# Early load of part of one expert's up matrix into the idle hT buffer, with the router's scratch moved into the front region

A Trainium2 kernel in raw Bass, reviewed for correctness before it was run.

## The reference

~~~python
import jax, jax.numpy as jnp
from jax import lax
import numpy as np
D_MODEL = 1024
BATCH = 1
SEQ = 256
DEPTH = 1
DEC_BATCH = 8
DEC_SEQ = 1
PAST_LEN = 1024
PAGE_SIZE = 128
POOL_WINDOWS = (2, 4, 8, 16)
N_POOL_GROUPS = len(POOL_WINDOWS)
POOL_GROUP_DIM = D_MODEL // 8
D_POOL = N_POOL_GROUPS * POOL_GROUP_DIM
POOL_STATE_LEN = max(POOL_WINDOWS) - 1
HEAD_DIM = 64
N_HEADS = D_MODEL // 128
D_ATT = N_HEADS * HEAD_DIM
Q_BLOCK = 128
FORGET_BIAS_INIT = 3.0
N_BRANCHES = 2
D_IN = D_POOL + 3 * D_ATT + N_HEADS + N_BRANCHES * D_MODEL
N_EXPERT_GROUPS = 4
EXPERTS_PER_GROUP = 8
N_EXPERTS = N_EXPERT_GROUPS * EXPERTS_PER_GROUP
TOP_K_IN_GROUP = 2
D_EXPERT = D_MODEL // 2
RMS_EPS = 1e-6
kernel_name = 'hybrid_pool_fox_hmoe_step'
def rmsnorm(x, g):
    xf = x.astype(jnp.float32)
    y = xf * lax.rsqrt(jnp.mean(xf * xf, axis=-1, keepdims=True) + RMS_EPS)
    return (y * g.astype(jnp.float32)).astype(x.dtype)
def split_projection(h, w_in, b_forget):
    z = h @ w_in
    o1 = D_POOL
    o2 = o1 + D_ATT
    o3 = o2 + D_ATT
    o4 = o3 + D_ATT
    o5 = o4 + N_HEADS
    u, q, k, v, f_logit, g_logit = jnp.split(z, [o1, o2, o3, o4, o5], axis=-1)
    head_shape = z.shape[:-1] + (N_HEADS, HEAD_DIM)
    logf = jax.nn.log_sigmoid((f_logit + b_forget).astype(jnp.float32))
    gates = g_logit.reshape(z.shape[:-1] + (N_BRANCHES, D_MODEL))
    return u, q.reshape(head_shape), k.reshape(head_shape), v.reshape(head_shape), logf, gates
def pool_mixer(u, prefix, start_pos, w_pool, pool_scale):
    B, T, _ = u.shape
    P = POOL_STATE_LEN
    ext = jnp.concatenate([prefix.astype(u.dtype), u], axis=1)
    cs = jnp.cumsum(ext.astype(jnp.float32), axis=1)
    cs = jnp.pad(cs, ((0, 0), (1, 0), (0, 0)))
    pos = start_pos + jnp.arange(T)
    uf = u.astype(jnp.float32)
    outs = []
    for g, w in enumerate(POOL_WINDOWS):
        lo, hi = g * POOL_GROUP_DIM, (g + 1) * POOL_GROUP_DIM
        win_sum = cs[:, P + 1:P + 1 + T, lo:hi] - cs[:, P + 1 - w:P + 1 - w + T, lo:hi]
        count = jnp.minimum(pos + 1, w).astype(jnp.float32)
        outs.append(win_sum / count[None, :, None] - uf[..., lo:hi])
    pooled = jnp.stack(outs, axis=2)
    mixed = jnp.einsum('btgc,gcd->btgd', pooled, w_pool.astype(jnp.float32)).reshape(B, T, D_POOL)
    mixed = mixed * pool_scale.astype(jnp.float32)
    return mixed.astype(u.dtype), ext[:, -P:]
def fox_block(q, c_q, q_pos, k, v, c_k, k_pos):
    s = jnp.einsum('bqhd,bkhd->bhqk', q.astype(jnp.float32), k.astype(jnp.float32)) * (HEAD_DIM ** -0.5)
    bias = jnp.transpose(c_q, (0, 2, 1))[:, :, :, None] - jnp.transpose(c_k, (0, 2, 1))[:, :, None, :]
    mask = k_pos[None, :] <= q_pos[:, None]
    s = jnp.where(mask[None, None], s + bias, -jnp.inf)
    p = jax.nn.softmax(s, axis=-1)
    return jnp.einsum('bhqk,bkhd->bqhd', p, v.astype(jnp.float32)).astype(v.dtype)
def fox_prompt(q, k, v, logf):
    B, T, H, Dh = q.shape
    c = jnp.cumsum(logf, axis=1)
    pos = jnp.arange(T)
    nb = T // Q_BLOCK
    qb = q.reshape(B, nb, Q_BLOCK, H, Dh).swapaxes(0, 1)
    cb = c.reshape(B, nb, Q_BLOCK, H).swapaxes(0, 1)
    pb = pos.reshape(nb, Q_BLOCK)
    out = lax.map(lambda a: fox_block(a[0], a[1], a[2], k, v, c, pos), (qb, cb, pb))
    return out.swapaxes(0, 1).reshape(B, T, H, Dh)
def fox_sample(q, k, v, logf, cache_k, cache_v, cache_logf, page_table):
    DB, T, H, Dh = q.shape
    past = page_table.shape[1] * PAGE_SIZE
    k_past = cache_k[page_table].reshape(DB, past, H, Dh)
    v_past = cache_v[page_table].reshape(DB, past, H, Dh)
    lf_past = cache_logf[page_table].reshape(DB, past, H)
    k_all = jnp.concatenate([k_past, k.astype(k_past.dtype)], axis=1)
    v_all = jnp.concatenate([v_past, v.astype(v_past.dtype)], axis=1)
    lf_all = jnp.concatenate([lf_past.astype(jnp.float32), logf], axis=1)
    c = jnp.cumsum(lf_all, axis=1)
    k_pos = jnp.arange(past + T)
    q_pos = past + jnp.arange(T)
    return fox_block(q, c[:, past:], q_pos, k_all, v_all, c, k_pos)
def merge_branches(pool_out, att_out, gate_logits, w_up_pool, w_up_att, w_out):
    B, T = pool_out.shape[:2]
    gates = jax.nn.sigmoid(gate_logits.astype(jnp.float32))
    y = gates[..., 0, :] * (pool_out @ w_up_pool).astype(jnp.float32) \
        + gates[..., 1, :] * (att_out.reshape(B, T, D_ATT) @ w_up_att).astype(jnp.float32)
    return y.astype(pool_out.dtype) @ w_out
def hier_moe(h, w_rg, b_rg, w_re, b_re, w_gate, w_up, w_down):
    B, T, D = h.shape
    N = B * T
    xf = h.reshape(N, D)
    gl = (xf @ w_rg).astype(jnp.float32) + b_rg.astype(jnp.float32)
    gprob = jax.nn.softmax(gl, axis=-1)
    g_idx = jnp.argmax(gl, axis=-1)
    g_w = jnp.take_along_axis(gprob, g_idx[:, None], axis=1)[:, 0]
    el = jnp.einsum('nd,gde->nge', xf, w_re).astype(jnp.float32) + b_re.astype(jnp.float32)
    el_sel = jnp.take_along_axis(el, g_idx[:, None, None], axis=1)[:, 0]
    top_v, top_i = lax.top_k(el_sel, TOP_K_IN_GROUP)
    top_w = jax.nn.softmax(top_v, axis=-1)
    within = jnp.sum(top_w[..., None] * jax.nn.one_hot(top_i, EXPERTS_PER_GROUP, dtype=jnp.float32), axis=1)
    gate = (g_w[:, None, None] * jax.nn.one_hot(g_idx, N_EXPERT_GROUPS, dtype=jnp.float32)[:, :, None]
            * within[:, None, :]).reshape(N, N_EXPERTS)
    def expert_step(acc, p):
        w1, w3, w2, ge = p
        hdn = jax.nn.silu(xf @ w1) * (xf @ w3)
        return acc + ge[:, None] * (hdn @ w2).astype(jnp.float32), None
    acc, _ = lax.scan(expert_step, jnp.zeros((N, D), jnp.float32), (w_gate, w_up, w_down, gate.T))
    return acc.astype(h.dtype).reshape(B, T, D)
def setup_inputs(seed: int = 0) -> dict:
    key = jax.random.key(seed)
    ks = jax.random.split(key, 24)
    n_pages = PAST_LEN // PAGE_SIZE
    n_used = DEC_BATCH * n_pages
    n_phys = n_used + max(n_used // 4, 1)
    nrm = jax.random.normal
    f32 = jnp.float32
    page_table = jax.random.permutation(ks[5], n_phys)[:n_used].reshape(DEC_BATCH, n_pages).astype(jnp.int32)
    return {
        'x_prompt': nrm(ks[0], (BATCH, SEQ, D_MODEL), f32),
        'x_sample': nrm(ks[1], (DEC_BATCH, DEC_SEQ, D_MODEL), f32),
        'cache_k': nrm(ks[2], (DEPTH, n_phys, PAGE_SIZE, N_HEADS, HEAD_DIM), f32),
        'cache_v': nrm(ks[3], (DEPTH, n_phys, PAGE_SIZE, N_HEADS, HEAD_DIM), f32),
        'cache_logf': jax.nn.log_sigmoid(FORGET_BIAS_INIT + 0.5 * nrm(ks[4], (DEPTH, n_phys, PAGE_SIZE, N_HEADS), f32)),
        'state_pool': nrm(ks[6], (DEPTH, DEC_BATCH, POOL_STATE_LEN, D_POOL), f32),
        'page_table': page_table,
        'norm_mix': 1.0 + 0.02 * nrm(ks[7], (DEPTH, D_MODEL), f32),
        'w_in': nrm(ks[8], (DEPTH, D_MODEL, D_IN), f32) * D_MODEL ** -0.5,
        'b_forget': FORGET_BIAS_INIT + 0.1 * nrm(ks[9], (DEPTH, N_HEADS), f32),
        'w_pool': nrm(ks[10], (DEPTH, N_POOL_GROUPS, POOL_GROUP_DIM, POOL_GROUP_DIM), f32) * POOL_GROUP_DIM ** -0.5,
        'pool_scale': 1.0 + 0.1 * nrm(ks[11], (DEPTH, D_POOL), f32),
        'w_up_pool': nrm(ks[12], (DEPTH, D_POOL, D_MODEL), f32) * D_POOL ** -0.5,
        'w_up_att': nrm(ks[13], (DEPTH, D_ATT, D_MODEL), f32) * D_ATT ** -0.5,
        'w_out': nrm(ks[14], (DEPTH, D_MODEL, D_MODEL), f32) * D_MODEL ** -0.5,
        'norm_ffn': 1.0 + 0.02 * nrm(ks[15], (DEPTH, D_MODEL), f32),
        'w_router_group': nrm(ks[16], (DEPTH, D_MODEL, N_EXPERT_GROUPS), f32) * D_MODEL ** -0.5,
        'b_router_group': 0.01 * nrm(ks[17], (DEPTH, N_EXPERT_GROUPS), f32),
        'w_router_expert': nrm(ks[18], (DEPTH, N_EXPERT_GROUPS, D_MODEL, EXPERTS_PER_GROUP), f32) * D_MODEL ** -0.5,
        'b_router_expert': 0.01 * nrm(ks[19], (DEPTH, N_EXPERT_GROUPS, EXPERTS_PER_GROUP), f32),
        'w_gate': nrm(ks[20], (DEPTH, N_EXPERTS, D_MODEL, D_EXPERT), f32) * D_MODEL ** -0.5,
        'w_up': nrm(ks[21], (DEPTH, N_EXPERTS, D_MODEL, D_EXPERT), f32) * D_MODEL ** -0.5,
        'w_down': nrm(ks[22], (DEPTH, N_EXPERTS, D_EXPERT, D_MODEL), f32) * D_EXPERT ** -0.5,
        'norm_final': 1.0 + 0.02 * nrm(ks[23], (D_MODEL,), f32),
    }
def reference(x_prompt, x_sample, cache_k, cache_v, cache_logf, state_pool, page_table,
              norm_mix, w_in, b_forget, w_pool, pool_scale, w_up_pool, w_up_att, w_out,
              norm_ffn, w_router_group, b_router_group, w_router_expert, b_router_expert,
              w_gate, w_up, w_down, norm_final):
    xp, xs = x_prompt, x_sample
    past = page_table.shape[1] * PAGE_SIZE
    kp_l, vp_l, lfp_l, poolp_l = [], [], [], []
    ks_l, vs_l, lfs_l, pools_l = [], [], [], []
    for l in range(DEPTH):
        h = rmsnorm(xp, norm_mix[l])
        u, q, k, v, logf, gl = split_projection(h, w_in[l], b_forget[l])
        zero_prefix = jnp.zeros((u.shape[0], POOL_STATE_LEN, D_POOL), u.dtype)
        pool_out, pool_new = pool_mixer(u, zero_prefix, 0, w_pool[l], pool_scale[l])
        att = fox_prompt(q, k, v, logf)
        xp = xp + merge_branches(pool_out, att, gl, w_up_pool[l], w_up_att[l], w_out[l])
        xp = xp + hier_moe(rmsnorm(xp, norm_ffn[l]), w_router_group[l], b_router_group[l],
                           w_router_expert[l], b_router_expert[l], w_gate[l], w_up[l], w_down[l])
        kp_l.append(k); vp_l.append(v); lfp_l.append(logf); poolp_l.append(pool_new)
        h = rmsnorm(xs, norm_mix[l])
        u, q, k, v, logf, gl = split_projection(h, w_in[l], b_forget[l])
        pool_out, pool_new = pool_mixer(u, state_pool[l], past, w_pool[l], pool_scale[l])
        att = fox_sample(q, k, v, logf, cache_k[l], cache_v[l], cache_logf[l], page_table)
        xs = xs + merge_branches(pool_out, att, gl, w_up_pool[l], w_up_att[l], w_out[l])
        xs = xs + hier_moe(rmsnorm(xs, norm_ffn[l]), w_router_group[l], b_router_group[l],
                           w_router_expert[l], b_router_expert[l], w_gate[l], w_up[l], w_down[l])
        ks_l.append(k); vs_l.append(v); lfs_l.append(logf); pools_l.append(pool_new)
    y_prompt = rmsnorm(xp, norm_final)
    y_sample = rmsnorm(xs, norm_final)
    return (y_prompt, y_sample,
            jnp.stack(kp_l), jnp.stack(vp_l), jnp.stack(lfp_l), jnp.stack(poolp_l),
            jnp.stack(ks_l), jnp.stack(vs_l), jnp.stack(lfs_l), jnp.stack(pools_l))
_drawn_inputs = setup_inputs
def setup_inputs(seed=0):
    import zlib
    import numpy as np
    out = dict(_drawn_inputs(seed))
    spreads = {}
    factors = {'cache_logf': 6.797,
     'b_router_group': 15.108,
     'b_router_expert': 13.207,
     'norm_final': 24.45,
     'norm_mix': 2.864,
     'norm_ffn': 3.51}
    for name, (base, spread) in spreads.items():
        noise = np.random.default_rng([zlib.crc32(name.encode()), seed]).standard_normal(out[name].shape)
        drawn = base * np.exp(spread * noise) if base else spread * noise
        out[name] = __import__('jax').numpy.asarray(drawn.astype(out[name].dtype))
    for name, factor in factors.items():
        out[name] = (out[name] * factor).astype(out[name].dtype)
    return out
~~~

## The kernel before

This version passed the check below.

Parts that the change does not touch are left out, as marked.

~~~python
import numpy as np
import concourse.bass as bass
from concourse import mybir
from contextlib import ExitStack
F32 = mybir.dt.float32
I32 = mybir.dt.int32
ALU = mybir.AluOpType
ACT = mybir.ActivationFunctionType
AX = mybir.AxisListType
P = 128
D = 1024
DK = D // P
SEQ = 256
PB = SEQ // P
NS = 8
TOK = SEQ + NS
TPAD = SEQ + 32
HEADS, HD = 8, 64
DC = HEADS * HD
CC = DC // P
PAGES = 8
NPHYS = 80
RUNS = 16
RLEN = P // RUNS
WINDOWS = (2, 4, 8, 16)
PLEN = 15
PAD = 16
F2 = 64 + 8
GROUPS, PER_GROUP = 4, 8
EXPERTS = GROUPS * PER_GROUP
FE = 512
FC = FE // P
EPS = 1e-6
QSCALE = HD ** -0.5
BIG = 1e30
C_U, C_Q, C_K, C_V = 0, 1, 2, 3
W_FORGET = 4 * DC
W_GATE = W_FORGET + HEADS
NT = 2 * DK
GPS = DC // P
CAP = 32
RANKS = 288
MAXOVER = 2 * TOK // CAP
QUART = D // 4
SROW = SEQ + 4 * CAP
SLOT = 4096
RING = 9
NSLOT = RING + 1
DEPTH = 3
FRONT = 6
LAST = EXPERTS - 1
ORDER = [(e, m) for e in range(LAST - 1) for m in range(3)] + [(LAST - 1, 0), (LAST - 1, 1), (LAST, 0), (LAST, 1), (LAST - 1, 2), (LAST, 2)]
def constants():
    s, t = np.arange(P)[:, None], np.arange(P)[None, :]
    p = np.arange(P)
    pick = np.zeros((P, P))
    pick[:PAGES] = np.arange(PAGES)[:, None] == t // RUNS
    sum8 = np.zeros((P, F2))
    for g in range(4):
        sum8[32 * g:32 * g + NS, 0:NS] = np.eye(NS)
        sum8[32 * g:32 * g + NS, 64:F2] = np.eye(NS)
    early = {
        "ident": np.eye(P),
        "row": p[:, None] % RUNS * 1.0,
        "pick": pick,
        "sum8": sum8,
# ... lines 67 to 69 left out
    late = {
# ... lines 71 to 73 left out
        "first": np.tile(np.arange(EXPERTS, 0, -1.0), (P, 1)),
        "block": np.tile(np.arange(1, 9) * float(CAP), (P, 1)),
# ... lines 76 to 85 left out
def moe_constants():
    p = np.arange(P)
    token_at = np.concatenate([np.tile(np.arange(SEQ) * 1.0, (P, 1)), np.full((P, 4 * CAP), -1.0)], 1)
    for g in range(4):
        token_at[g * CAP:(g + 1) * CAP, SEQ + g * CAP:SEQ + g * CAP + NS] = SEQ + np.arange(NS)
    return {
        "rank": np.tile(np.arange(1, RANKS + 1) * 1.0, (P, 1)),
# ... lines 93 to 101 left out
def build(nc, t):
# ... lines 103 to 105 left out
    with ctx:
        def sb(name, shape, dt=F32):
            return ctx.enter_context(nc.sbuf_tensor(name, shape, dt))
        def sem(name):
            return ctx.enter_context(nc.semaphore(name))
# ... lines 111 to 126 left out
        C = {n: cpa[:, a:b].rearrange("p (g n) -> p g n", g=CC) for n, (a, b) in cp.items()}
# ... lines 128 to 138 left out
        E = {n: cea[:, a:b] for n, (a, b) in ce.items()}
        L = {n: cla[:, a:b] for n, (a, b) in cl.items()}
# ... lines 141 to 165 left out
        NFRONT = 7150
# ... lines 167 to 195 left out
        scs = carve(NS * 9 * HEADS).rearrange("p (b j n) -> p b j n", b=NS, j=9)
        m1 = carve(NS * HEADS).rearrange("p (b n) -> p b n", b=NS)
        dg = carve(NS * HEADS)[0:NS * HEADS]
        mk = carve(DC)
        f_ln = mk[0:F2, 0:TOK]
        sums = carve(NS * HEADS).rearrange("p (b n) -> p b n", b=NS)
        dens, pnew = m1, scs[:, :, PAGES]
        spread_p = front[:, 0:NS * PAGES * 32 + 24]
        pvals = front[:, 0:NS * PAGES * 32].rearrange("p (b j w) -> p b j w", b=NS, j=PAGES)[:, :, :, 24:]
        sqout = mixedT.rearrange("p c n -> p (c n)")[:, 0:D]
        sqout2 = x9[:, 3 * D:4 * D]
        h2 = carve(3 * D, 0).rearrange("p (b n) -> p b n", b=3)
        xg = carve(QUART)
        xgT = carve(QUART).rearrange("p (c g s) -> p c g s", c=2, g=4)
        sel = carve(2 * 3 * CAP).rearrange("p (i b n) -> p i b n", i=2, b=3)
        back = carve(2 * SROW).rearrange("p (i n) -> p i n", i=2)
        gu = carve(QUART)
        sg = carve(P).rearrange("p (c g s) -> p c g s", c=2, g=2)
        hE = carve(P).rearrange("p (c g s) -> p c g s", c=2, g=2)
        hLast = xg[:, 0:P].rearrange("p (c g s) -> p c g s", c=2, g=2)
        ysb = carve(2 * QUART).rearrange("p (i n) -> p i n", i=2)
        cma = carve(nm)
        M = {n: cma[:, a:b] for n, (a, b) in cm.items()}
        wE = carve(3 * EXPERTS).rearrange("p (b n) -> p b n", b=3)
        rankp = carve(3 * EXPERTS).rearrange("p (b n) -> p b n", b=3)
        tabs = carve(2 * EXPERTS)
        pw = carve(3 * 2).rearrange("p (b i) -> p b i", b=3)
        tab2 = carve(2)
        normq = carve(QUART)
        yq = carve(QUART)
        wts = carve(6).rearrange("p (c b) -> p c b", c=2)
        hTf = hT[:].rearrange("p k n -> p (k n)")
        used = [0]
        def temp(n):
            used[0] += n
            assert used[0] <= DK * TPAD
            return hTf[:, used[0] - n:used[0]]
        lg = temp(3 * 36).rearrange("p (b n) -> p b n", b=3)
        ra, e1, e2, rr = (temp(3 * 32).rearrange("p (b n) -> p b n", b=3) for _ in range(4))
        em8, first8, top8, ra8 = (temp(3 * 8).rearrange("p (b n) -> p b n", b=3) for _ in range(4))
        cs, over, ones8 = blocks[:], wf[:].rearrange("p k n -> p (k n)"), L["mask"]
        r_gm, r_m1, r_m2, r_top, r_gs, r_ts, tex = (temp(3).unsqueeze(2) for _ in range(7))
        r_oh, r_t4, gex = (temp(3 * GROUPS).rearrange("p (b n) -> p b n", b=3) for _ in range(3))
        rank = temp(6).rearrange("p (b c) -> p b c", b=3)
        selS = temp(3 * 2 * CAP).rearrange("p (b c s) -> p b c s", b=3, c=2)
        lst = temp(1)
        selE = part[:, 0:3 * 2 * 2 * EXPERTS].rearrange("p (b c i e) -> p b c i e", b=3, c=2, i=2)
        normf = temp(D)
        blkI = sb("blkI", [1, 1 + 2 * MAXOVER], I32)
        psum = ctx.enter_context(nc.psum_tensor("bank", [P, 8 * 512], F32))
        bank = [psum[:, i * 512:(i + 1) * 512] for i in range(8)]
        BIG0, BIG1, PART, SUM, QB, CHAIN, SCORES, TR = range(8)
        PAIR, PAIRT = (SCORES, QB), (TR, SUM)
        XBANK = (BIG0, BIG1, SCORES, TR)
        RAWX = (PART, SUM, QB, CHAIN)
        GATHER, GATEUP, TDOWN, SACC, ACC = BIG0, PART, SUM, BIG1, QB
        acc = psum[:, ACC * 512:(ACC + 4) * 512].rearrange("p (q b n) -> p q b n", q=4, b=2)
        filled = [sem(f"bank{i}_filled") for i in range(8)]
        taken = [sem(f"bank{i}_taken") for i in range(8)]
        qd = nc.dram_tensor("q_scratch", [NS, DC], F32).ap()
        def proj(c):
            return [("proj", CC * c + n) for n in range(CC)]
        def keys(b):
            return [("keys", 4 * b + n) for n in range(4)]
        U, Q, K, V = (proj(c) for c in (C_U, C_Q, C_K, C_V))
        PLAN = Q[:2] + [("forget", 0)] + Q[2:3] + [("fsum", 0)] + Q[3:] + [("pages", 0)] + U[:1] + [("nat", C_Q)] + U[1:3] + [("forgetT", 0)] + U[3:] + [("bias", 0)] + keys(0)[:2]
        PLAN += K[:1] + keys(0)[2:3] + [("nat", C_U), ("psum", 0), ("psum", 1)] + K[1:2] + keys(0)[3:] + [("pool", 0), ("psum", 2)] + K[2:3] + keys(1)[:2] + K[3:] + keys(1)[2:] + [("psum", 3)]
        PLAN += V[:1] + [("nat", C_K), ("sprod", 0)] + keys(2)[:2] + V[1:2] + keys(2)[2:] + V[2:3] + [("snew", 0), ("scores", 0)] + keys(3)[:1] + V[3:] + [("smax", 0)]
        BESIDE = {0: [("nat", C_V), ("hnorm", 0)], 1: [("pT", 0)], 2: [("scores", 1), ("pv", 0)], 3: [("smax", 1)], 4: [("hnorm", 1)], 5: [("pT", 1), ("mix", 0), ("mix", 1)],
                  6: [("scores", 2), ("pv", 1), ("mix", 2), ("mix", 3)], 7: [("smax", 2)], 8: [("hnorm", 2), ("scores", 3)], 9: [("pT", 2)], 10: [("pv", 2), ("smax", 3)], 11: [("hnorm", 3)],
                  12: [("pT", 3), ("pv", 3)]}
        KEYS_AT = (13, 14, 16, 18, 19, 20, 22, 24, 26, 27, 28, 30, 31, 32)
# ... lines 268 to 274 left out
        WHO = ((C_U, C_U), (C_Q, C_K), (C_Q, C_K), (C_V, C_V))
# ... lines 276 to 283 left out
        STREAM = sorted(uses, key=lambda item: PLAN.index(uses[item][0]))
        last_step, where, before = [-1] * FRONT, {}, {}
        for item in STREAM:
            q = last_step.index(min(last_step))
            before[item] = [i for i in where if where[i] == q][-1:]
            where[item], last_step[q] = q, PLAN.index(uses[item][1])
        loaded, slot_count, page_count = {}, [0] * NSLOT, [0] * NSLOT
        for item in STREAM:
            counts = page_count if item[0] in "KV" else slot_count
            counts[where[item]] += 16
            loaded[item] = counts[where[item]]
        SLOT_BASE = list(slot_count)
        last_step += [PLAN.index(("pv", CC - 1)), PLAN.index(("merge", DK - 1)), PLAN.index(("merge", DK - 1)), PLAN.index(("route", 0))]
        QROW_AT = 1
        FREED = sorted(range(NSLOT), key=lambda q: last_step[q])
        home = {item: FREED[n % NSLOT] for n, item in enumerate(ORDER)}
        arrived = {item: SLOT_BASE[home[item]] + 16 * (n // NSLOT + 1) for n, item in enumerate(ORDER)}
        later_home = [home[0, m] for m in range(3)]
        later_base = [SLOT_BASE[q] + 16 * sum(home[item] == q for item in ORDER if item[0] < LAST) for q in later_home]
        dead = slot[home[LAST - 3, 2]]
        yst = dead[:, 0:2 * D].rearrange("p (b n) -> p b n", b=2)
        sqend = dead[:, 3 * D:]
        turn, fills, big = {}, [0] * 8, [0]
        def assign(b, *label):
            if b is None:
                b = (BIG0, BIG1)[big[0] % 2]
                big[0] += 1
            turn[label] = (b, fills[b])
            fills[b] += 1
        rows_of = (P, P, NS)
        for step, a in PLAN:
            if step == "proj":
                assign({CC * C_Q + 2: SCORES, CC * C_Q + 3: TR}.get(a), "proj", a // CC, a % CC)
# ... lines 317 to 373 left out
        s_hinv = sem("prompt_sums_inverted")
        s_kused, s_m1, s_pex, s_psm = (sem(n) for n in (
            "K_slots_used", "page_max_ready", "decode_probs_ready", "prob_sums_ready"))
        s_kprod, s_qd = sem("key_products_ready"), sem("queries_written")
        s_vused, s_blank = sem("V_slots_used"), sem("spread_probs_cleared")
        s_qb = [sem(f"query_broadcast{i}") for i in range(3)]
        s_rmax, s_exp, s_probs, s_merge = sem("row_max_ready"), sem("prompt_exp_ready"), sem("probs_ready"), sem("branches_merged")
        s_gsh, s_gex, s_tsh, s_tex = (sem(n) for n in ("group_logits_shifted", "group_exp_ready", "top_logits_shifted", "top_exp_ready"))
        s_rr, s_slots, s_lst, s_blk, s_wr = (sem(n) for n in (
            "routed_ready", "slot_factors_ready", "blocks_listed", "blocks_transposed", "router_ready"))
        s_inj, s_sel, s_gath, s_xg, s_xt, s_xgT = (sem(n) for n in (
            "residual_injected", "selection_ready", "tokens_gathered", "tokens_copied", "tokens_transposed", "tokensT_ready"))
        s_gu, s_gusb, s_guT, s_sg, s_hE, s_dn, s_ysb, s_back, s_comb = (sem(n) for n in (
            "gate_up_in_psum", "gate_up_copied", "gate_up_transposed",
            "silu_ready", "hidden_ready", "down_in_psum", "expert_rows_ready", "return_map_ready", "rows_combined"))
        s_sel2, s_tab, s_tab2 = sem("later_selection_ready"), sem("later_table_in_psum"), sem("later_table_copied")
        s_last = [sem(f"last_expert_part{i}_loaded") for i in range(8)]
        s_ssum = sem("sample_squares_summed")
        s_xgE = sem("first_tokens_even_chunks_ready")
        s_fin, s_cnt = sem("final_rows_ready"), sem("block_count_ready")
        in_moe, in_nq = sem("moe_consts_in"), sem("norm_final_quarters_in")
        w_in = t["w_in"][0]
        y_s = t["y_sample"].rearrange("b s (q n) -> q (b s) n", q=4)
        cache = {"K": t["cache_k"][0].rearrange("g r h d -> g r (h d)"), "V": t["cache_v"][0].rearrange("g r h d -> g r (h d)")}
        PAGE_LOADS = {}
        for item in STREAM:
            if item[0] in "KV":
                PAGE_LOADS.setdefault(PLAN.index(uses[before[item][0]][1]) if before[item] else -1, []).append(item)
        ready = {("q", b): PLAN.index(("nat", C_Q)) for b in range(2)}
        ready.update({item: PLAN.index(uses[before[item][0]][1]) if before[item] else -1 for item in STREAM if item[0] not in "KV"})
        LOADS = sorted(ready, key=lambda item: (ready[item], STREAM.index(item) if item in STREAM else -1))
        ident8 = ident[0:NS, 0:NS]
        BLOCKS = ((2, NS), (0, P), (1, P))
        BLOCKS_AT = 6
        def count_full(*label):
            b, n = turn[label]
            return filled[b], n + 1
# ... lines 411 to 423 left out
        def wait_loaded(eng, *item):
            eng.wait_ge((s_pages if item[0] in "KV" else s_slot)[where[item]], loaded[item])
            return slot[where[item]]
        def load_matrix(eng, e, m, q):
            src = t[("w_gate", "w_up", "w_down")[m]][0, bass.ds(e, 1)]
            if m < 2:
                eng.dma_start(slot[q], src.rearrange("e (p k) f -> p (e k f)", p=P)).then_inc(s_slot[q], 16)
            else:
                eng.dma_start(slot[q].rearrange("p (g n) -> p g n", g=2), src.rearrange("e (g p c) n -> p (e g) (c n)", g=2, p=P)).then_inc(s_slot[q], 16)
        def later_blocks(eng, step):
            eng.wait_ge(s_cnt, 1)
# ... lines 435 to 441 left out
        def _(sp):
# ... lines 443 to 454 left out
            for kind, a in LOADS:
# ... lines 456 to 465 left out
                if kind == "w" and a in (1, 2):
                    ks = slice(DK // 2 * (a - 1), DK // 2 * a)
                    sp.dma_start(dst.rearrange("p (k n) -> p k n", k=DK // 2),
                                 w_in[:, C_Q * DC:C_Q * DC + D].rearrange("(p k) n -> p k n", p=P)[:, ks]).then_inc(done, 16)
                elif kind in "wg":
                    first = W_GATE + a * DC if kind == "g" else a * DC
                    sp.dma_start(dst.rearrange("p (k n) -> p k n", k=DK), w_in[:, first:first + DC].rearrange("(p k) n -> p k n", p=P)).then_inc(done, 16)
                else:
                    src = (t["w_up_pool"][0] if a == 0 else t["w_up_att"][0]) if kind == "up" else t["w_out"][0][:, a * DC:(a + 1) * DC]
                    sp.dma_start(dst.rearrange("p (k n) -> p k n", k=CC if kind == "up" else DK), src.rearrange("(k p) n -> p k n", p=P)).then_inc(done, 16)
            for n, q in enumerate(FREED):
                if q < FRONT:
                    sp.wait_ge(*count_used([i for i in STREAM if where[i] == q][-1]))
                elif q == 6:
                    sp.wait_ge(*count_full("pv", CC - 1))
                    sp.wait_ge(out_tok, 16 * 3)
                elif q == 7:
                    sp.wait_ge(*count_full("merge", DK - 1))
                elif q == 8:
                    sp.wait_ge(s_merge, DK)
                else:
                    sp.wait_ge(s_inj, 1)
                load_matrix(sp, *ORDER[n], q)
            def slot_used(n):
                e, m = ORDER[n - NSLOT]
                sp.wait_ge(s_gu if m < 2 else s_dn, e + 1)
            for n in range(NSLOT, len(ORDER)):
                e, m = ORDER[n]
                q = home[e, m]
                slot_used(n)
                if ORDER[n - DEPTH][0] < LAST:
                    sp.wait_ge(s_slot[home[ORDER[n - DEPTH]]], arrived[ORDER[n - DEPTH]])
                if e < LAST:
                    load_matrix(sp, e, m, q)
                elif m == 0:
                    slot_used(n + 1)
                    for half in range(2):
                        for gu_half in range(2):
                            src = t[("w_gate", "w_up")[gu_half]][0, LAST].rearrange("(p k) f -> p k f", p=P)
                            ks = slice(4 * half, 4 * half + 4)
                            sp.dma_start(slot[home[LAST, gu_half]].rearrange("p (k n) -> p k n", k=DK)[:, ks], src[:, ks]).then_inc(s_last[2 * half + gu_half], 16)
                elif m == 2:
                    src = t["w_down"][0, LAST].rearrange("(g p c) n -> p g c n", g=2, p=P)
                    for j in range(FC):
                        sp.dma_start(slot[q].rearrange("p (j n) -> p j n", j=FC)[:, j], src[:, j // 2, j % 2]).then_inc(s_last[4 + j], 16)
            def later_block(r):
                sp.wait_ge(s_comb, r + EXPERTS)
                e = sp.value_load(blkI[0:1, bass.ds(r + 1, 1)], min_val=0, max_val=EXPERTS - 1)
# ... lines 514 to 522 left out
            for q in range(2):
                sp.dma_start(y_s[q], yq[q * CAP:q * CAP + NS]).then_inc(out_y, 16)
            sp.wait_ge(out_ys, 16 * 2)
            sp.wait_ge(out_y, 16 * (PB + 2))
# ... lines 527 to 529 left out
        def _(pool):
# ... lines 531 to 551 left out
            gather_forgets()
            pool.wait_ge(s_slot[where["w", 0]], 16)
            now = slice(PAD, PAD + SEQ)
            gather_pages(-1)
            for i, (step, a) in enumerate(PLAN):
# ... lines 557 to 580 left out
                elif step == "psum":
                    pool.wait_ge(*count_full("forgetT"))
                    for n in (2 * a - 4, 2 * a - 3):
                        win = (winA[:, 0], winB[:, 0], winA[:, 2], winB[:, 2])[n]
# ... lines 585 to 595 left out
                elif step == "m1":
                    pool.wait_ge(*count_full("mix", CC - 1))
                    pool.wait_ge(s_m1, 1)
                    g.memset(spread_p, 0.0).then_inc(s_blank, 1)
        @block.scalar
        def _(act):
# ... lines 602 to 608 left out
            def full(*label):
                act.wait_ge(*count_full(*label))
                return bank[turn[label][0]]
            links = [0]
# ... lines 613 to 627 left out
            for b, n in ((0, P), (2, NS)):
                act.wait_ge(*((in_xs, 16) if b == 2 else (in_xp, 16)))
                mean_square(b, n, sqout)
            act.wait_ge(s_sqd, 1)
# ... lines 632 to 647 left out
            for step, a in PLAN:
# ... lines 649 to 677 left out
                elif step == "keys" and a % 4 == QROW_AT and a // 4 + 2 < NS:
                    b = a // 4 + 2
                    if b == 2:
                        act.wait_ge(s_qd, 16)
                        act.wait_ge(*count_full("fsum"))
                    else:
                        act.wait_ge(s_kprod, 4 * (b - 2))
# ... lines 685 to 690 left out
                elif step == "dpv" and a % 4 == 3:
                    src = full("dpv", a // 4)
                    if a // 4:
                        act.wait_ge(*count_full("datt", a // 4 - 1))
                    s.copy(mk, src[:]).then_inc(taken[PART], 1)
                elif step == "mix":
# ... lines 697 to 716 left out
                elif step == "pT":
                    for f in range(2):
                        src = full("pT", a, f)
                        if a:
                            act.wait_ge(*count_full("pv", a - 1))
                        s.copy(probsT[:, f], src[:, 0:3 * P]).then_inc(taken[PAIRT[f]], 1)
                elif step == "pv":
                    s.copy(attT[:, a, 0:SEQ], full("pv", a)[:, 0:SEQ]).then_inc(taken[TR], 1)
                elif step == "out":
# ... lines 726 to 728 left out
                    for g in range(4):
                        act.dma_start(normq[g * CAP:(g + 1) * CAP], t["norm_final"][g * QUART:(g + 1) * QUART].partition_broadcast(CAP)).then_inc(in_nq, 16)
                    act.wait_ge(out_tok, 16 * 3)
                    for c in range(DK):
                        act.wait_ge(*count_taken("out", c))
                        if c > 2:
                            act.wait_ge(s_xsum, c - 2)
                        s.activation(sqc[:, c % 2, 0:TOK] if c else sqsum[:, 0:TOK], xT[:, c, 0:TOK], ACT.Square, scale=D ** -0.5).then_inc(s_xsq, 1)
                elif step == "norm":
                    act.wait_ge(s_pad, 7)
# ... lines 739 to 752 left out
                elif step == "route":
                    act.wait_ge(s_inj, 1)
                    act.dma_start(normf, t["norm_final"].partition_broadcast(P)).then_inc(in_nf, 16)
                    s.activation(warm, eps, ACT.Exp)
                    act.wait_ge(s_gsh, 1)
# ... lines 758 to 763 left out
            def gathered(n):
                act.wait_ge(s_gath, n + 1)
                s.copy(xg, bank[GATHER][:, 0:QUART]).then_inc(s_xg, 1)
            gathered(0)
            for e in range(EXPERTS):
                if e < LAST:
                    hidden(e)
                    gathered(e + 1)
            act.wait_ge(s_hE, LAST)
            hidden(LAST, GATHER)
            def later_block(r):
# ... lines 775 to 779 left out
            act.wait_ge(s_smp, n_later + EXPERTS)
            s.activation(sqend[:, 0:QUART], bank[SACC][:, 0:QUART], ACT.Square, scale=D ** -0.5, accum_out=rowsq[:, 2]).then_inc(s_sq, 1)
            act.wait_ge(s_comb, n_later + EXPERTS)
            for half in range(2):
# ... lines 784 to 794 left out
            for q in range(2, 4):
                act.dma_start(y_s[q], yq[q * CAP:q * CAP + NS]).then_inc(out_ys, 16)
        @block.vector
        def _(dve):
# ... lines 799 to 804 left out
            def full(*label):
                dve.wait_ge(*count_full(*label))
                return bank[turn[label][0]]
            v.memset(eps, EPS).then_inc(s_pad, 1)
# ... lines 809 to 812 left out
            v.memset(nmax, 0.0).then_inc(s_pad, 1)
            v.memset(xT[:, :, TOK:TPAD], 0.0).then_inc(s_pad, 1)
            def roots(blocks, squares, count):
                a, r, t2 = rowsq[:, blocks], root[:, blocks], rowt[:, blocks]
# ... lines 817 to 852 left out
            def run_plan():
                for step, a in PLAN:
# ... lines 855 to 912 left out
                    elif step == "keys":
                        b, pair = a // 4, a % 4
                        ks = wait_loaded(dve, "K", b).rearrange("p (j n) -> p j n", j=PAGES)[:, 2 * pair:2 * pair + 2]
                        dve.wait_ge(s_qb[b % 3], 16 * (b // 3) + 16)
                        v.tensor_tensor(ks, ks, queries[b % 3].unsqueeze(1).to_broadcast([P, 2, DC]), ALU.mult).then_inc(s_kprod, 1)
                        dve.wait_ge(s_kprod, a + 1)
                        v.tensor_reduce(scs[:, b, 2 * pair:2 * pair + 2], ks.rearrange("p j (h d) -> p j h d", h=HEADS), AX.X, ALU.add).then_inc(s_kused, 1)
                    elif step == "m1":
                        dve.wait_ge(s_kused, 4 * NS)
# ... lines 922 to 947 left out
                    elif step == "smax":
                        for f in range(2):
                            src, pr = full("scores", a, f), probs[:, f]
                            if a:
                                dve.wait_ge(*count_full("pT", a - 1, f))
                            else:
                                dve.wait_ge(*count_full("forgetT"))
                            hh = 2 * a + f
                            v.scalar_tensor_tensor(pr[:, 0:P], src[:, 0:P], cq[:, 0, hh:hh + 1], L["mask"][:, P:2 * P], ALU.add, ALU.add)
# ... lines 957 to 997 left out
                    elif step == "route":
                        route()
            def first_of_equals(out, values, top, n, scratch):
                link(v.tensor_reduce(top, values, AX.X, ALU.max))
                link(v.tensor_tensor(scratch, values, top.to_broadcast([P, 3, n]), ALU.is_equal))
# ... lines 1003 to 1005 left out
            def select(e):
                if e >= 2:
                    dve.wait_ge(s_gath, e - 1)
                v.tensor_tensor(sel[:, e % 2], rankp[:, :, e:e + 1].to_broadcast([P, 3, CAP]),
                                M["rank"][:, 0:CAP].unsqueeze(1).to_broadcast([P, 3, CAP]), ALU.is_equal).then_inc(s_sel, 1)
            nq = nffn[:].rearrange("p (g c) -> p c g", c=2)
            def turned(n, first=False):
# ... lines 1013 to 1019 left out
            def route():
# ... lines 1021 to 1035 left out
                def spread(out, chosen):
                    return v.tensor_tensor(out.rearrange("p b (g e) -> p b g e", g=GROUPS), by_group,
                                           chosen.unsqueeze(2).to_broadcast([P, 3, GROUPS, PER_GROUP]), ALU.mult)
                spread(rr, ra8).then_inc(s_rr, 1)
                v.tensor_tensor(gex, grp, r_gm.to_broadcast([P, 3, GROUPS]), ALU.subtract).then_inc(s_gsh, 1)
                v.tensor_tensor(tex, r_m2, r_m1, ALU.subtract).then_inc(s_tsh, 1)
                spread(e1, first8)
                link(spread(e2, top8))
                dve.wait_ge(in_moe, 16)
                v.scalar_tensor_tensor(rankp, full("ranks")[:, 0:96].rearrange("p (b n) -> p b n", b=3), 1.0, rr, ALU.add, ALU.mult).then_inc(taken[BIG0], 1)
                dve.wait_ge(*count_taken("ranks"))
                select(0)
# ... lines 1048 to 1063 left out
                v.tensor_tensor(selS, M["rank"][:, 0:CAP].unsqueeze(1).unsqueeze(1).to_broadcast([P, 3, 2, CAP]),
                                rank.unsqueeze(3).to_broadcast([P, 3, 2, CAP]), ALU.is_equal).then_inc(s_slots, 1)
            def slot_table():
                src = full("tables")
# ... lines 1068 to 1070 left out
            def list_blocks():
# ... lines 1072 to 1074 left out
                link(v.tensor_scalar(over, cs, L["part"], None, ALU.is_le))
                v.tensor_reduce(lst, over, AX.X, ALU.add).then_inc(s_lst, 1)
                link(v.tensor_copy(blkI[0:1, 0:1], cs[0:1, 255:256]))
                link(v.tensor_copy(pw[:, :, 0], L["token"]))
# ... lines 1079 to 1083 left out
            def return_map(i, ids, weights):
                v.tensor_scalar(back[:, i], M["token_at"], ids, weights, ALU.is_equal, ALU.mult).then_inc(s_back, 1)
            def gate_up(n):
                dve.wait_ge(s_gu, n + 1)
                v.tensor_copy(gu.rearrange("p (c n) -> p c n", c=2), bank[GATEUP][:, 0:QUART].rearrange("p (n c) -> p c n", c=2)).then_inc(s_gusb, 1)
            def hidden(n, out=hE, b=TDOWN):
                dve.wait_ge(s_sg, n + 1)
                v.tensor_tensor(out, sg, bank[b][:, 0:QUART].rearrange("p (c g s) -> p c g s", c=2, g=4)[:, :, 2:4], ALU.mult).then_inc(s_hE, 1)
            def rows(n, i, b=TDOWN):
                dve.wait_ge(s_dn, n + 1)
                v.tensor_copy(ysb[:, i], bank[b][:, 0:QUART]).then_inc(s_ysb, 1)
            run_plan()
            for e in range(EXPERTS):
# ... lines 1097 to 1120 left out
            def later_block(r):
# ... lines 1122 to 1125 left out
                v.tensor_tensor(sel[:, 0], rankp[:, :, bass.ds(e, 1)].to_broadcast([P, 3, CAP]),
                                M["rank"][:, bass.ds(j * CAP + CAP, CAP)].unsqueeze(1).to_broadcast([P, 3, CAP]), ALU.is_equal).then_inc(s_sel2, 1)
                dve.wait_ge(s_tab, r + 1)
                link2 = v.tensor_copy(tab2, bank[TDOWN][:, 0:2])
# ... lines 1130 to 1144 left out
            for half in (1, 0):
                if half == 0:
                    dve.wait_ge(s_sq, 5)
                qs = slice(2 * half, 2 * half + 2)
                v.tensor_tensor(ysq[:, qs], acc[:, qs], nfq[:, qs].unsqueeze(2).to_broadcast([P, 2, PB, QUART]), ALU.mult).then_inc(s_prod, 1)
            dve.wait_ge(s_ssum, 1)
            v.tensor_copy(rowsq[:, 2], bank[GATEUP][:, 0:1]).then_inc(s_rsum, 1)
# ... lines 1152 to 1157 left out
            v.tensor_scalar(yst[:, 0], yst[:, 0], root[:, 0], None, ALU.mult).then_inc(s_fin, 1)
            v.scalar_tensor_tensor(yq, bank[SACC][:, 0:QUART], root[:, 2], normq, ALU.mult, ALU.mult).then_inc(s_fin, 1)
        @block.tensor
        def _(pe):
# ... lines 1162 to 1183 left out
                    g = c // 2
                    last = m.matmul(bank[SACC][CAP * g:CAP * (g + 1), c % 2 * P:(c % 2 + 1) * P], xT[:, c, SEQ:TPAD], ident,
                                    start=c % 2 == 0, stop=False, skip_group_check=True)
                last.then_inc(s_inj, 1)
            def gather(i):
                for b, n in BLOCKS:
                    for g in range(4):
                        last = m.matmul(bank[GATHER][CAP * g:CAP * (g + 1), 0:QUART], sel[0:n, i, b], h2[0:n, b, g * QUART:(g + 1) * QUART],
                                        start=b == 2, stop=b == 1)
                last.then_inc(s_gath, 1)
            def turn_tokens(n):
                pe.wait_ge(s_xg, n + 1)
                for c in range(2):
                    last = m.transpose(bank[GATHER][:, c * P:(c + 1) * P], xg[:, c * P:(c + 1) * P], ident)
                last.then_inc(s_xt, 1)
            def gate_up(pair, ks):
                for k in ks:
                    for g in range(4):
                        w = slot[pair[g // 2]].rearrange("p (k n) -> p k n", k=DK)
                        last = m.matmul(bank[GATEUP][32 * g:32 * g + 32, 0:256], xgT[:, k % 2, k // 2], w[:, k, 256 * (g % 2):256 * (g % 2) + 256],
                                        start=k == 0, stop=k == DK - 1)
                return last
            def turn_hidden(n, b=TDOWN):
                pe.wait_ge(s_gusb, n + 1)
                for c in range(2):
                    last = m.transpose(bank[b][:, c * P:(c + 1) * P], gu[:, c * P:(c + 1) * P], ident)
                last.then_inc(s_guT, 1)
            def down(q, js, hE=hE, to=TDOWN):
                wd = slot[q].rearrange("p (k n) -> p k n", k=FC)
                for j in js:
                    for g in range(4):
                        last = m.matmul(bank[to][32 * g:32 * g + 32, 0:256], hE[:, j % 2, j // 2], wd[:, j, 256 * g:256 * g + 256],
                                        start=j == 0, stop=j == FC - 1)
                return last
# ... lines 1218 to 1277 left out
            for step, a in PLAN:
# ... lines 1279 to 1370 left out
                elif step == "dpv":
# ... lines 1372 to 1376 left out
                    for j in range(PAGES):
                        g = 32 * (j % 4)
                        at = 32 * (a * PAGES + j) + 24 - HEADS * (a % 4)
                        last = m.matmul(out[g:g + 32, :], front[:, at:at + 32], pages[:, j], start=a % 4 == 0 and j < 4, stop=a % 4 == 3 and j >= 4)
                    last.then_inc(filled[PART] if a % 4 == 3 else s_vused, 1)
                elif step == "datt":
                    out = free("datt", a)
# ... lines 1384 to 1473 left out
                elif step == "route":
# ... lines 1475 to 1480 left out
                    m.matmul(out[:, EXPERTS:3 * EXPERTS], ones, rr[:, 0].unsqueeze(1).to_broadcast([P, 2, EXPERTS]), start=False, stop=False, skip_group_check=True)
                    m.matmul(out[:, 2 * EXPERTS:3 * EXPERTS], ones, rr[:, 1], start=False, stop=True, skip_group_check=True).then_inc(filled[BIG0], 1)
                    keep_warm(PART, 2)
                    pe.wait_ge(*count_taken("ranks"))
# ... lines 1485 to 1490 left out
            def hidden_gates(e):
                pair = home[e, 0], home[e, 1]
                if e == 0:
                    pe.wait_ge(s_slot[home[e, 0]], arrived[e, 0])
                    pe.wait_ge(s_slot[home[e, 1]], arrived[e, 1])
                    pe.wait_ge(s_xgE, 1)
                    gate_up(pair, range(0, DK, 2))
                pe.wait_ge(s_xgT, e + 1)
                if e:
                    pe.wait_ge(s_gusb, e)
                if e == BLOCKS_AT + 1:
                    pe.wait_ge(s_cnt, 1)
                if e == 0:
                    gate_up(pair, range(1, DK, 2)).then_inc(s_gu, 1)
                elif e < LAST:
                    pe.wait_ge(s_slot[home[e, 0]], arrived[e, 0])
                    pe.wait_ge(s_slot[home[e, 1]], arrived[e, 1])
                    gate_up(pair, range(DK)).then_inc(s_gu, 1)
                else:
                    pe.wait_ge(s_last[0], 16)
                    pe.wait_ge(s_last[1], 16)
                    gate_up(pair, range(4))
                    pe.wait_ge(s_last[2], 16)
                    pe.wait_ge(s_last[3], 16)
                    gate_up(pair, range(4, DK)).then_inc(s_gu, 1)
            def down_rows(e):
                pe.wait_ge(s_hE, e + 1)
                pe.wait_ge(s_slot[home[e, 2]], arrived[e, 2])
                down(home[e, 2], range(FC)).then_inc(s_dn, 1)
            for e in range(LAST):
                if e == LAST - 1:
                    pe.wait_ge(s_gusb, e)
                    for _ in range(4):
# ... lines 1524 to 1543 left out
                if e == BLOCKS_AT:
                    pe.wait_ge(s_gusb, e + 1)
                    pe.wait_ge(s_lst, 1)
                    m.matmul(bank[GATEUP][0:1, 0:MAXOVER], lst, ident[:, 0:MAXOVER], start=True, stop=True).then_inc(s_blk, 1)
            pe.wait_ge(s_hE, LAST + 1)
            for j in range(FC):
                if j == 1:
# ... lines 1551 to 1555 left out
            def later_block(r):
# ... lines 1557 to 1563 left out
                pe.wait_ge(s_xgT, r + (EXPERTS + 1))
                pe.wait_ge(s_slot[later_home[0]], 16 * r + (later_base[0] + 16))
                pe.wait_ge(s_slot[later_home[1]], 16 * r + (later_base[1] + 16))
                gate_up(later_home, range(DK)).then_inc(s_gu, 1)
                turn_hidden(r + EXPERTS)
                pe.wait_ge(s_hE, r + (EXPERTS + 1))
                pe.wait_ge(s_slot[later_home[2]], 16 * r + (later_base[2] + 16))
                down(later_home[2], range(FC)).then_inc(s_dn, 1)
                combine(r + EXPERTS, 0)
# ... lines 1573 to 1576 left out
_INS = ["x_prompt", "x_sample", "cache_k", "cache_v", "cache_logf", "state_pool", "page_table", "norm_mix", "w_in", "b_forget",
        "w_pool", "pool_scale", "w_up_pool", "w_up_att", "w_out", "norm_ffn", "w_router_group", "b_router_group",
        "w_router_expert", "b_router_expert", "w_gate", "w_up", "w_down", "norm_final"]
_OUTS = [("y_prompt", (1, SEQ, D)), ("y_sample", (NS, 1, D)), ("new_k_prompt", (1, 1, SEQ, HEADS, HD)), ("new_v_prompt", (1, 1, SEQ, HEADS, HD)),
         ("new_logf_prompt", (1, 1, SEQ, HEADS)), ("new_pool_prompt", (1, 1, PLEN, DC)), ("new_k_sample", (1, NS, 1, HEADS, HD)),
         ("new_v_sample", (1, NS, 1, HEADS, HD)), ("new_logf_sample", (1, NS, 1, HEADS)), ("new_pool_sample", (1, NS, PLEN, DC))]
def kernel(**inputs):
# ... lines 1584 to 1591 left out
    t = {name: nc.dram_tensor(name, a.shape, mybir.dt.from_np(a.dtype), kind="ExternalInput").ap() for name, a in arrays.items()}
    for name, shape in _OUTS:
        t[name] = nc.dram_tensor(name, shape, F32, kind="ExternalOutput").ap()
# ... lines 1595 to 1598 left out
~~~

## The change

The weight ring has ten slots, and its next load must wait for a slot to be freed, so the load queue has idle time around the start of the expert phase. The change uses the hT buffer, idle once the output projection is done, to fetch the first two k-chunks of the first matrix beyond the ring (w_up of expert 3). The ring load of that matrix then carries only the other six chunks, and the gate/up matmuls of that expert read chunks 0 and 1 from the new place. To free hT, the router's temporaries move into the columns that later hold the return maps and the gate/up copy, and the block list gets a column of its own.

~~~diff
--- before.py
+++ after.py
@@ -47,8 +47,9 @@
 RING = 9
 NSLOT = RING + 1
 DEPTH = 3
 FRONT = 6
+AHEAD_K = 2
 LAST = EXPERTS - 1
 ORDER = [(e, m) for e in range(LAST - 1) for m in range(3)] + [(LAST - 1, 0), (LAST - 1, 1), (LAST, 0), (LAST, 1), (LAST - 1, 2), (LAST, 2)]
 def constants():
     s, t = np.arange(P)[:, None], np.arange(P)[None, :]
@@ -207,8 +208,9 @@
         h2 = carve(3 * D, 0).rearrange("p (b n) -> p b n", b=3)
         xg = carve(QUART)
         xgT = carve(QUART).rearrange("p (c g s) -> p c g s", c=2, g=4)
         sel = carve(2 * 3 * CAP).rearrange("p (i b n) -> p i b n", i=2, b=3)
+        back_at = at[0]
         back = carve(2 * SROW).rearrange("p (i n) -> p i n", i=2)
         gu = carve(QUART)
         sg = carve(P).rearrange("p (c g s) -> p c g s", c=2, g=2)
         hE = carve(P).rearrange("p (c g s) -> p c g s", c=2, g=2)
@@ -224,24 +226,28 @@
         normq = carve(QUART)
         yq = carve(QUART)
         wts = carve(6).rearrange("p (c b) -> p c b", c=2)
         hTf = hT[:].rearrange("p k n -> p (k n)")
+        ahead = hTf[:, 0:AHEAD_K * FE].rearrange("p (k f) -> p k f", k=AHEAD_K)
+        normf = hTf[:, AHEAD_K * FE:AHEAD_K * FE + D]
+        scratch = front[:, back_at:back_at + 2 * SROW + QUART]
         used = [0]
         def temp(n):
             used[0] += n
-            assert used[0] <= DK * TPAD
-            return hTf[:, used[0] - n:used[0]]
+            assert used[0] <= 2 * SROW + QUART
+            return scratch[:, used[0] - n:used[0]]
+        rr = temp(3 * 32).rearrange("p (b n) -> p b n", b=3)
+        selS = temp(3 * 2 * CAP).rearrange("p (b c s) -> p b c s", b=3, c=2)
+        assert used[0] <= 2 * SROW
         lg = temp(3 * 36).rearrange("p (b n) -> p b n", b=3)
-        ra, e1, e2, rr = (temp(3 * 32).rearrange("p (b n) -> p b n", b=3) for _ in range(4))
+        ra, e1, e2 = (temp(3 * 32).rearrange("p (b n) -> p b n", b=3) for _ in range(3))
         em8, first8, top8, ra8 = (temp(3 * 8).rearrange("p (b n) -> p b n", b=3) for _ in range(4))
         cs, over, ones8 = blocks[:], wf[:].rearrange("p k n -> p (k n)"), L["mask"]
         r_gm, r_m1, r_m2, r_top, r_gs, r_ts, tex = (temp(3).unsqueeze(2) for _ in range(7))
         r_oh, r_t4, gex = (temp(3 * GROUPS).rearrange("p (b n) -> p b n", b=3) for _ in range(3))
         rank = temp(6).rearrange("p (b c) -> p b c", b=3)
-        selS = temp(3 * 2 * CAP).rearrange("p (b c s) -> p b c s", b=3, c=2)
-        lst = temp(1)
+        lst = stat[:, 25:26]
         selE = part[:, 0:3 * 2 * 2 * EXPERTS].rearrange("p (b c i e) -> p b c i e", b=3, c=2, i=2)
-        normf = temp(D)
         blkI = sb("blkI", [1, 1 + 2 * MAXOVER], I32)
         psum = ctx.enter_context(nc.psum_tensor("bank", [P, 8 * 512], F32))
         bank = [psum[:, i * 512:(i + 1) * 512] for i in range(8)]
         BIG0, BIG1, PART, SUM, QB, CHAIN, SCORES, TR = range(8)
@@ -297,8 +303,10 @@
         QROW_AT = 1
         FREED = sorted(range(NSLOT), key=lambda q: last_step[q])
         home = {item: FREED[n % NSLOT] for n, item in enumerate(ORDER)}
         arrived = {item: SLOT_BASE[home[item]] + 16 * (n // NSLOT + 1) for n, item in enumerate(ORDER)}
+        AHEAD = ORDER[NSLOT]
+        assert AHEAD[1] == 1
         later_home = [home[0, m] for m in range(3)]
         later_base = [SLOT_BASE[q] + 16 * sum(home[item] == q for item in ORDER if item[0] < LAST) for q in later_home]
         dead = slot[home[LAST - 3, 2]]
         yst = dead[:, 0:2 * D].rearrange("p (b n) -> p b n", b=2)
@@ -385,8 +393,9 @@
             "residual_injected", "selection_ready", "tokens_gathered", "tokens_copied", "tokens_transposed", "tokensT_ready"))
         s_gu, s_gusb, s_guT, s_sg, s_hE, s_dn, s_ysb, s_back, s_comb = (sem(n) for n in (
             "gate_up_in_psum", "gate_up_copied", "gate_up_transposed",
             "silu_ready", "hidden_ready", "down_in_psum", "expert_rows_ready", "return_map_ready", "rows_combined"))
+        s_ahead = sem("chunks_ahead_of_ring_loaded")
         s_sel2, s_tab, s_tab2 = sem("later_selection_ready"), sem("later_table_in_psum"), sem("later_table_copied")
         s_last = [sem(f"last_expert_part{i}_loaded") for i in range(8)]
         s_ssum = sem("sample_squares_summed")
         s_xgE = sem("first_tokens_even_chunks_ready")
@@ -483,8 +492,11 @@
                     sp.wait_ge(*count_full("merge", DK - 1))
                 elif q == 8:
                     sp.wait_ge(s_merge, DK)
                 else:
+                    sp.wait_ge(*count_full("out", DK - 1))
+                    src = t["w_up"][0, AHEAD[0]].rearrange("(p k) f -> p k f", p=P)
+                    sp.dma_start(ahead, src[:, 0:AHEAD_K]).then_inc(s_ahead, 16)
                     sp.wait_ge(s_inj, 1)
                 load_matrix(sp, *ORDER[n], q)
             def slot_used(n):
                 e, m = ORDER[n - NSLOT]
@@ -494,9 +506,12 @@
                 q = home[e, m]
                 slot_used(n)
                 if ORDER[n - DEPTH][0] < LAST:
                     sp.wait_ge(s_slot[home[ORDER[n - DEPTH]]], arrived[ORDER[n - DEPTH]])
-                if e < LAST:
+                if (e, m) == AHEAD:
+                    src = t["w_up"][0, e].rearrange("(p k) f -> p k f", p=P)
+                    sp.dma_start(slot[q].rearrange("p (k f) -> p k f", k=DK)[:, AHEAD_K:], src[:, AHEAD_K:]).then_inc(s_slot[q], 16)
+                elif e < LAST:
                     load_matrix(sp, e, m, q)
                 elif m == 0:
                     slot_used(n + 1)
                     for half in range(2):
@@ -1195,12 +1210,12 @@
                 pe.wait_ge(s_xg, n + 1)
                 for c in range(2):
                     last = m.transpose(bank[GATHER][:, c * P:(c + 1) * P], xg[:, c * P:(c + 1) * P], ident)
                 last.then_inc(s_xt, 1)
-            def gate_up(pair, ks):
+            def gate_up(pair, ks, up_ahead=0):
                 for k in ks:
                     for g in range(4):
-                        w = slot[pair[g // 2]].rearrange("p (k n) -> p k n", k=DK)
+                        w = ahead if g >= 2 and k < up_ahead else slot[pair[g // 2]].rearrange("p (k n) -> p k n", k=DK)
                         last = m.matmul(bank[GATEUP][32 * g:32 * g + 32, 0:256], xgT[:, k % 2, k // 2], w[:, k, 256 * (g % 2):256 * (g % 2) + 256],
                                         start=k == 0, stop=k == DK - 1)
                 return last
             def turn_hidden(n, b=TDOWN):
@@ -1504,9 +1519,11 @@
                     gate_up(pair, range(1, DK, 2)).then_inc(s_gu, 1)
                 elif e < LAST:
                     pe.wait_ge(s_slot[home[e, 0]], arrived[e, 0])
                     pe.wait_ge(s_slot[home[e, 1]], arrived[e, 1])
-                    gate_up(pair, range(DK)).then_inc(s_gu, 1)
+                    if e == AHEAD[0]:
+                        pe.wait_ge(s_ahead, 16)
+                    gate_up(pair, range(DK), AHEAD_K if e == AHEAD[0] else 0).then_inc(s_gu, 1)
                 else:
                     pe.wait_ge(s_last[0], 16)
                     pe.wait_ge(s_last[1], 16)
                     gate_up(pair, range(4))
~~~

## The check

The check is the build for the chip, then a run in the instruction-level simulator with its race detector on. The run must end, and the outputs must be finite and agree with the reference within bounds. The ways it can end:

A. it passes
B. a data race: two accesses to the same memory (SBUF, PSUM or DRAM) that nothing orders, a PSUM bank conflict among them
C. a semaphore race: a wait that different increments can meet, or an increment or clear that is not ordered with a wait and can change what the wait sees
D. deadlock or hang: instructions wait on each other for ever, whether the build finds the cycle, the simulator stops, or the run times out
E. NaN or inf turns up in an output or on the way
F. wrong values: finite, but they differ from the reference by more than the check allows
G. a read of memory that was never written or still holds another tile's data, or an access out of bounds
H. the build refuses the kernel: no space, an operand or instruction that the hardware rules do not allow, or a check of the builder such as low-precision accumulation
I. the chip stops the program with an error

## The review, before the run

**The matrix loaded ahead.** `AHEAD = ORDER[NSLOT]` is `ORDER[10] = (3, 1)`, so `w_up` is the right source and the assert holds. Slot 9 has the latest last step, so it is last in `FREED`. The `else` branch therefore runs once, and `s_ahead` rises once, to 16.

Both partial loads use `"(p k) f -> p k f"`, the same row order as `load_matrix`. Chunks 0–1 go to `ahead` and chunks 2–7 to `slot[q][:, 2:]`. In `gate_up`, `g >= 2` is exactly the up half (`pair[g // 2]`). `k < up_ahead` picks `ahead`, so the stale chunks 0–1 of the slot are never read. Expert 3 takes the `e < LAST` branch, which waits for both slots and for `s_ahead`. Safe.

**Ring counts.** The partial load still adds 16 to `s_slot[q]`. `arrived`, `later_base` and the `n - DEPTH` wait at n = 13 are therefore unchanged. The next load into that slot still waits for `s_gu` or `s_dn`. Safe.

**hT.** It has 8·288 = 2304 columns; `ahead` takes 0:1024 and `normf` 1024:2048, so they are disjoint.
- The new DMA waits for `count_full("out", DK - 1)`. PE completes in order, so every earlier PE read of hT is over.
- A later reader would race. The router logits are the candidate, because `normf` waits for `s_inj`.
- `s_wr` ("router_ready") and the norm gain applied through `nq` point to scaled router weights on raw xT, so hT looks dead by then.
- The squares in `sqc`/`sqsum` are written after `act.wait_ge(out_tok, 16 * 3)`. That suggests they reuse output staging rather than hT.
- `keep_warm` in the route step ran beside temporaries in hT before, so it does not read those columns there. A warm-up read between out and route cannot be excluded from what is shown.

**Scratch size.** There are 2·384 + 256 = 1024 columns. The temporaries take 96 + 192 + 108 + 288 + 96 + 21 + 36 + 6 = 843, and `rr` with `selS` end at 288, below 768. Both asserts hold. No SBUF is added.

**Scratch lifetime at the end.**
- PE reads `rr` for the ranks, and DVE waits for `full("ranks")`.
- PE reads `selS` for the tables. `return_map` uses values from `slot_table`, which waits for `full("tables")`, before it overwrites `back`.
- `rank`, the `r_*` values, `gex` and `tex` reach into `gu`. DVE overwrites `gu` only in the expert loop, after `route()` has ended with `selS`.
- ACT's work on `gex` and `tex` is closed by `s_gex` and `s_tex`.
- `lst` is read by PE at expert 6, after both regions have been reused. It was rightly moved to `stat[:, 25:26]`.

**Scratch lifetime at the start.** This area is now written in the norm and route steps, earlier than `back` and `gu` were. By carve order it is columns 3776:4800 of `front`, clear of `h2` (0:3072), `xg`, `xgT` and `sel`. The first write on DVE follows its waits in the out step, so the projection, merge and out reads on PE lie behind it. A store still reading this area would need a wait that falls between route and expert 0; none is visible.

**Uninitialised reads.** hT's token columns were written in all partitions, but `front` may not be. If `lg[:, 2]` were written only for the sample rows, ops over `[P, 3, ...]` would now read other leftovers. The route ops shown work on all 128 partitions, so a full write of `lg` is likely.

**Deadlock.** SP's new wait precedes `s_inj`, which it already awaited, and PE needs no SP load in between. Safe.

**Numerics.** Same operands and accumulation order.

Least trust: the early reuse of hT and `front` against users not shown, then whether `stat` column 25 exists and is free.

A 78%, B 9%, C 1%, D 1%, E 2%, F 3%, G 3%, H 3%, I 0%.
Forecast: A.

## The result

The version failed with a data race.

~~~text
RaceCondition: Single-core race (core 0)
WRITE(front) without proper synchronization with prior op READ(front) which is DVE instruction #279, but this WRITE is only synchronized with DVE instructions through #278.
Prior Instruction I-1669 : DVE TensorTensor wait:S[dve_link]>=73 out=[dt.float32@front_set+3872:[[7150, 128], [1, 192]]] in=[dt.float32@front_set+5568:[[7150, 128], [0, 3], [0, 2], [1, 32]], dt.float32@front_set+4613:[[7150, 128], [1, 6], [0, 32]]] op=AluOpType.is_equal  update:S[slot_factors_ready]++1
Current Instruction I-1673 : DVE TensorCopy wait:S[gate_up_in_psum]>=1 out=[dt.float32@front_set+4544:[[7150, 128], [1, 256]]] in=[dt.float32@bank_set+1024:[[4096, 128], [1, 2], [2, 128]]]  update:S[gate_up_copied]++1
~~~

## The repair

A later version passed the same check. Against the failing version:

~~~diff
--- before.py
+++ after.py
@@ -231,26 +231,25 @@
         normf = hTf[:, AHEAD_K * FE:AHEAD_K * FE + D]
         scratch = front[:, back_at:back_at + 2 * SROW + QUART]
         used = [0]
         def temp(n):
             used[0] += n
             assert used[0] <= 2 * SROW + QUART
             return scratch[:, used[0] - n:used[0]]
         rr = temp(3 * 32).rearrange("p (b n) -> p b n", b=3)
         selS = temp(3 * 2 * CAP).rearrange("p (b c s) -> p b c s", b=3, c=2)
-        assert used[0] <= 2 * SROW
+        rank = temp(6).rearrange("p (b c) -> p b c", b=3)
+        r_gm, r_m1, r_m2, r_top, r_gs, r_ts, tex = (temp(3).unsqueeze(2) for _ in range(7))
+        r_oh, r_t4, gex = (temp(3 * GROUPS).rearrange("p (b n) -> p b n", b=3) for _ in range(3))
         lg = temp(3 * 36).rearrange("p (b n) -> p b n", b=3)
         ra, e1, e2 = (temp(3 * 32).rearrange("p (b n) -> p b n", b=3) for _ in range(3))
         em8, first8, top8, ra8 = (temp(3 * 8).rearrange("p (b n) -> p b n", b=3) for _ in range(4))
         cs, over, ones8 = blocks[:], wf[:].rearrange("p k n -> p (k n)"), L["mask"]
-        r_gm, r_m1, r_m2, r_top, r_gs, r_ts, tex = (temp(3).unsqueeze(2) for _ in range(7))
-        r_oh, r_t4, gex = (temp(3 * GROUPS).rearrange("p (b n) -> p b n", b=3) for _ in range(3))
-        rank = temp(6).rearrange("p (b c) -> p b c", b=3)
         lst = stat[:, 25:26]
         selE = part[:, 0:3 * 2 * 2 * EXPERTS].rearrange("p (b c i e) -> p b c i e", b=3, c=2, i=2)
         blkI = sb("blkI", [1, 1 + 2 * MAXOVER], I32)
         psum = ctx.enter_context(nc.psum_tensor("bank", [P, 8 * 512], F32))
         bank = [psum[:, i * 512:(i + 1) * 512] for i in range(8)]
         BIG0, BIG1, PART, SUM, QB, CHAIN, SCORES, TR = range(8)
         PAIR, PAIRT = (SCORES, QB), (TR, SUM)
         XBANK = (BIG0, BIG1, SCORES, TR)
         RAWX = (PART, SUM, QB, CHAIN)
~~~

## Which parts matter

Each of these was run through the same check:

- only the part of the repair at lines 240 to 240 (from `assert used[0] <= 2 * SROW`) of the failing version: failed with a data race, as before

## Why

The fault is a write-after-read on the Vector engine between the last instruction of `route()` and the first `gate_up` copy. The change created it by placing `rank` inside the columns of `gu`.

**Where the columns lie.** The tool gives `selS` as `front_set+3872`. `selS` starts 96 columns into `scratch`, after `rr`, so `back_at` is 3776. `back` holds 2·384 = 768 columns, so `gu` is 4544 to 4799, and the tool shows the copy writing 256 columns from 4544.

In the failing version the temporaries before `rank` are:
- `rr` 96, `selS` 192, `lg` 108
- `ra`, `e1`, `e2` 288
- the four 8-wide ones 96
- the seven 3-wide ones 21
- the three 12-wide ones 36

These make 837, so `rank` is 4613 to 4618, the address in the message. That is inside `gu`. Before the change `rank` was in hT and could not meet `gu`.

**Why nothing orders the pair.** I-1669 is the `selS` comparison, which reads `rank.unsqueeze(3)` and ends with `.then_inc(s_slots, 1)`. I-1673 is `v.tensor_copy(gu...)`, guarded by `dve.wait_ge(s_gu, n + 1)` with n = 0.

On PE, `hidden_gates(0)` waits before the first `s_gu` increment for the two weight slots, `s_xgE` and `s_xgT`. None is `s_slots`. By the message, the copy is synchronized only with DVE work through #278, and the `selS` instruction is #279. The two run on one engine in program order, but the detector does not count that as an order. The assert `used[0] <= 2 * SROW` kept `rr` and `selS` out of `gu`, but said nothing of `rank`, the operand from which `selS` is computed.

**What the repair does.** It defines `rank` directly after `selS` and deletes the later definition. `rank` is then 288 columns in, at 4064 to 4069, inside `back[:, 0]`. The first later writer printed there is `return_map`. That depends on the slot table (`full("tables")`), which PE builds from `selS`. The read of `rank` is therefore finished before those columns change. The calls of `return_map` and the table's own matmul and wait are not printed, but the repaired version passed. This removes the overlap with `gu`, so it is a cure and not a silencing.

The start of `gu` now holds three columns of `em8` and all of `first8`, `top8` and `ra8`. The printed readers of the last three are the `spread` calls, which precede `selS` in `route()`. They are therefore among the DVE work through #278 that the copy is already synchronized with.

**The part run alone.** The hunk at line 240 failed as before. If it is taken as the whole replacement of that line, it adds the early definitions but leaves the late ones, which bind the names again. `rank` then starts at 351 + 108 + 288 + 96 + 21 + 36 = 900, or 4676, still in `gu`. If only the assert is dropped, `rank` stays at 4613. The deletion below is needed either way.

Dropping the assert has no bearing: after the moved lines `used[0]` is 351, so it would still hold. Moving `rank` alone, with its late definition deleted, is a smaller change that should answer this message (not run).

**Not settled.** It is not shown whether the `r_*` values, `tex` or `gex` would have raced next, since some of their readers are in lines left out and the tool printed one conflict. The loads into `ahead`, the `s_ahead` count and `lst` in `stat` are unchanged in the version that passed.

## On a chip

Nothing shown settles it. The Trainium skill's page "VectorE: DVE Perf Modes" reports stale data for a same-engine read after a write with no semaphore, but measures no write overtaking an earlier instruction's read. If the copy did overtake, `rank` would hold gate/up values and `selS` would place tokens wrongly; with an in-order queue and a copy that must first wait for matmuls, that looks unlikely.

## The review in hindsight

The review worked out the overlap and then closed it with a wrong step: "`rank`, the `r_*` values, `gex` and `tex` reach into `gu`. DVE overwrites `gu` only in the expert loop, after `route()` has ended with `selS`." It took DVE program order as enough to order a DVE write after a DVE read. It did not ask which semaphore carries the completion of `selS` back to DVE.

The printed code bears on both points. This kernel makes DVE wait on its own increments: `dve.wait_ge(s_kprod, a + 1)` stands between a multiply and a reduce that are both DVE instructions (a read after a write), and `link(...)` wraps many others. `selS` increments `s_slots`, while `gate_up` waits only for `s_gu`. The PE waits printed before the first `s_gu` increment do not include `s_slots`.

For `back` the review did trace such a chain, through `full("tables")`. The same question put to `gu` would have shown that no printed wait supplies one.

It placed least trust in unseen users of hT and `front` and in `stat` column 25, away from the pair that failed, and gave B 9%.

## What to carry to other kernels

When temporaries move into a buffer that is reused later, list for each one its last reader and the first later writer of the same columns, and name the wait or explicit drain that joins them, also when both are on one engine such as DVE. Program order on one engine did not satisfy the race detector here. Trace what the writer's wait really proves: a wait on another engine's increment does not by itself cover this engine's own instructions, so ask which of them the other engine had waited for, directly or through others, before that increment. When a result is kept out of a reused region, check the operands it is computed from as well.
